# A change to a kernel

A Trainium2 kernel in Tile for eight cores. Each change is traced through the code before it is run; then its result is given, and at the end why.

## The inputs

From the reference program:

~~~python
D_MODEL = 1024
BATCH = 1
SEQ = 256
DEPTH = 1
DIFF_HEADS = D_MODEL // 256
DIFF_QK_DIM = 64
DIFF_V_DIM = 2 * DIFF_QK_DIM
DIFF_WIDTH = DIFF_HEADS * DIFF_V_DIM
MOBA_HEADS = D_MODEL // 128
MOBA_HEAD_DIM = 64
MOBA_WIDTH = MOBA_HEADS * MOBA_HEAD_DIM
MOBA_BLOCK = 256
MOBA_TOPK = 3
MIX_WIDTH = DIFF_WIDTH + MOBA_WIDTH
Q_BLOCK = 128
DIFF_QK_COLS = DIFF_HEADS * 2 * DIFF_QK_DIM
IN_COLS = 2 * DIFF_QK_COLS + DIFF_WIDTH + 3 * MOBA_WIDTH
REL_BUCKETS = 32
REL_MAX_DIST = 128
N_BIAS_COLS = 2 * DIFF_HEADS + MOBA_HEADS
PEER_HEADS = 8
PEER_NKEYS = 128
PEER_N_EXPERTS = PEER_NKEYS * PEER_NKEYS
PEER_KEY_DIM = 128
PEER_TOPK = 16
PEER_CHUNK = 128
NORM_EPS = 1e-6
NEG_INF = -1e30
kernel_name = 'hymba_diffattn_moba_peer_block'
_drawn_inputs = setup_float32
def setup_float32(seed: int = 0) -> dict:
    key = jax.random.key(0)
    ks = jax.random.split(key, 18)
    D = D_MODEL
    f32 = jnp.float32
    nrm = lambda k, shape, s: jax.random.normal(k, shape, f32) * s
    return {
        'x': nrm(ks[0], (BATCH, SEQ, D), 1.0),
        'c': nrm(ks[1], (BATCH, D), 1.0),
        'rel_bias': nrm(ks[2], (REL_BUCKETS, N_BIAS_COLS), 0.5),
        'w_ada': nrm(ks[3], (DEPTH, D, 6 * D), D ** -0.5),
        'b_ada': nrm(ks[4], (DEPTH, 6 * D), 0.02),
        'norm1_g': 1.0 + nrm(ks[5], (DEPTH, D), 0.05),
        'w_in': nrm(ks[6], (DEPTH, D, IN_COLS), D ** -0.5),
        'diff_lambda': nrm(ks[7], (DEPTH, 4, DIFF_QK_DIM), 0.1),
        'diff_subln_g': 1.0 + nrm(ks[8], (DEPTH, DIFF_V_DIM), 0.05),
        'w_out': nrm(ks[9], (DEPTH, MIX_WIDTH, D), MIX_WIDTH ** -0.5),
        'norm2_g': 1.0 + nrm(ks[10], (DEPTH, D), 0.05),
        'peer_wq': nrm(ks[11], (DEPTH, D, PEER_HEADS * 2 * PEER_KEY_DIM), D ** -0.5),
        'peer_keys': nrm(ks[12], (DEPTH, PEER_HEADS, 2, PEER_NKEYS, PEER_KEY_DIM), PEER_KEY_DIM ** -0.5),
        'peer_u': nrm(ks[13], (DEPTH, PEER_N_EXPERTS, D), D ** -0.5),
        'peer_v': nrm(ks[14], (DEPTH, PEER_N_EXPERTS, D), PEER_HEADS ** -0.5),
        'final_g': 1.0 + nrm(ks[15], (D,), 0.05),
    }
def setup_float32(seed=0):
    import zlib
    import numpy as np
    out = dict(_drawn_inputs(seed))
    spreads = {}
    factors = {}
    for name, (base, spread) in spreads.items():
        noise = np.random.default_rng([zlib.crc32(name.encode()), seed]).standard_normal(out[name].shape)
        drawn = base * np.exp(spread * noise) if base else spread * noise
        out[name] = __import__('jax').numpy.asarray(drawn.astype(out[name].dtype))
    for name, factor in factors.items():
        out[name] = (out[name] * factor).astype(out[name].dtype)
    return out
def setup_inputs():
    return {k: jnp.asarray(v).astype(jnp.bfloat16) for k, v in setup_float32(0).items()}
~~~

## The kernel

This version passes the check below. Parts that the changes do not touch are left out, as marked.

~~~python
import math
import ml_dtypes
import numpy as np
import concourse.bass as bass
from concourse import mybir
BF = mybir.dt.bfloat16
F32 = mybir.dt.float32
I32 = mybir.dt.int32
U32 = mybir.dt.uint32
U16 = mybir.dt.uint16
ALU = mybir.AluOpType
ACT = mybir.ActivationFunctionType
AX = mybir.AxisListType
EPS = 1e-6
CORES = ("core_a", "core_b", "hbm")
def input_shard_spec():
    return {
        "c": (None, CORES),
        "w_ada": (None, CORES, None),
        "w_out": (None, None, CORES),
        "peer_wq": (None, None, CORES),
        "peer_keys": (None, CORES, None, None, None),
        "peer_u": (None, CORES, None),
        "peer_v": (None, CORES, None),
        "final_g": (CORES,),
    }
def _bucket(n):
    n = np.asarray(n)
    nf = np.maximum(n, 1).astype(np.float32)
    large = 16 + (np.log(nf / np.float32(16)) / np.float32(math.log(8.0)) * np.float32(16)).astype(np.int32)
    return np.where(n < 16, n, np.minimum(large, 31))
# ... lines 32 to 53 left out
def kernel(tc, ins, outs):
    nc = tc.nc
    v, a, g, pe, sp = nc.vector, nc.scalar, nc.gpsimd, nc.tensor, nc.sync
# ... lines 57 to 61 left out
    def after(x, y):
        tc.add_manual_dep(
            x.ins, y.ins.name,
            mybir.DependencyInfo(mybir.DependencyClass.Sync, mybir.DependencyReason.DATA),
            reason="issue order of loads",
        )
    from contextlib import ExitStack
    with ExitStack() as st:
        P = st.enter_context(tc.sbuf_pool(name="sb", bufs=1))
        UP = st.enter_context(tc.sbuf_pool(name="up", bufs=4))
        PS = st.enter_context(tc.psum_pool(name="ps", bufs=1))
        DR = st.enter_context(tc.tile_pool(name="dr", bufs=1, space=bass.MemoryType.DRAM))
        shares = {"xt": "sA", "O10": "sA", "xn": "sB", "O20": "sB", "wqT": "sC", "O11": "sC",
                  "xT": "sD", "O21": "sD", "wada": "sE", "Ag": "sE", "hT": "sF", "WA0": "sF", "win": "sG", "WA1": "sG",
                  "dg": "sH", "ot0": "sH", "junk2": "sI", "ot1": "sI", "rb": "sJ", "rs2": "sJ",
                  "wq": "sK", "h2n": "sK", "wS1": "sK", "wk": "sM", "wS0": "sM",
                  "oc": "sN", "g2b": "sN", "pr": "sO", "yS0": "sO", "wo": "sP", "yS1": "sP", "spk0": "spk", "spk1": "spk", "sp20": "sp2", "sp21": "sp2"}
        def T(shape, dt, name):
            return P.tile(shape, dt, name=name, tag=shares.get(name, name))
        def mm_ps(shape=(128, 512), dt=F32):
            return PS.tile(list(shape), dt, tag="mm", bufs=4, name="mm")
        def tr_ps(shape=(128, 1024), dt=BF):
            return PS.tile(list(shape), dt, tag="tr", bufs=2, name="tr")
        E = mybir.EngineType
        st.enter_context(tc.manual_schedule(engines={E.PE, E.DVE, E.Activation, E.Pool, E.SP}))
        mp1 = T([128, 16], F32, "mp1"); mr1 = T([128, 8, 16], F32, "mr1")
        mp2 = T([128, 32], F32, "mp2"); mr2 = T([128, 8, 32], F32, "mr2")
        atT = T([128, 256], BF, "atT"); atA = T([128, 8, 256], BF, "atA")
        x1b = T([128, 256], BF, "x1b"); x1A = T([128, 8, 256], BF, "x1A")
        ssS = T([1, 256], F32, "ssS"); ssA = T([8, 256], F32, "ssA")
        eS = [T([48, 8, 16], BF, f"eS{t}") for t in range(2)]
        eR = [T([128, 3, 16], BF, f"eR{t}") for t in range(2)]
        wS = [None, None]
        wR = [T([128, 8, 16, 16], BF, f"wR{t}") for t in range(2)]
        yS = [None, None]
        yR = [T([128, 8, 128], BF, f"yR{t}") for t in range(2)]
        fS = [T([128, 66], I32, f"fS{t}") for t in range(2)]
        fR = [T([128, 8, 66], I32, f"fR{t}") for t in range(2)]
        shared = [mr1, mr2, atA, x1A, ssA, *eR, *wR, *yR, *fR]
        cc = st.enter_context(tc.collective(
            replica_groups=[list(range(8))], shared_outs=[s[:] for s in shared], sems=len(shared)))
        sem_of = {id(s): cc.sems[i] for i, s in enumerate(shared)}
        def xchg(dst, src, dst_ap=None, src_ap=None, **pat):
            s = sem_of[id(dst)]
            d = dst[:] if dst_ap is None else dst_ap
            inc = cc.remote_dma_broadcast_einops(d, src[:] if src_ap is None else src_ap, remote_sem=s, **pat)
            cc.wait_inc(s, inc, acquire=[dst[:]])
        AG = dict(repeat="R p f -> S p R f")
        blob = T([128, 640], BF, "blob")
# ... lines 111 to 113 left out
        xt = T([128, 2, 1024], BF, "xt")
        wada = T([128, 6144], BF, "wada")
        a.dma_start(out=ccol[:], in_=ins["c"].rearrange("o p -> p o"))
        a.dma_start(out=relx[0:32, :], in_=ins["rel_bias"][:, :])
        a.preload_act_table_set("natural_log_exp_and_others")
        for t in range(2):
            sp.dma_start(out=xt[:, t, :], in_=ins["x"][0, t * 128:(t + 1) * 128, :])
        sp.dma_start(out=blob[:], in_=blob_d[:, :])
        sp.dma_start(out=wada[:, 0:2048], in_=ins["w_ada"][0, :, 0:2048])
# ... lines 123 to 126 left out
        pid = sp.partition_id()
        sel = T([16, 2], BF, "sel")
        sp.dma_start(out=sel[:], in_=sel_d[bass.ds(pid, 1), :, :].rearrange("o a b -> (o a) b"))
# ... lines 130 to 132 left out
        L = {}
        def load_win(j):
            L["win", j] = sp.dma_start(out=win[:, j, :, :], in_=wview[:, :, bass.ds(cb + j * 512, 128)])
        load_win(0)
        flg = T([128, 18], F32, "flg")
        sp.dma_start(out=flg[:], in_=flags_d[bass.ds(pid, 1), :].broadcast_to([128, 18]))
        lamt = T([128, 4, 64], BF, "lamt")
        g.dma_start(out=lamt[:], in_=ins["diff_lambda"].rearrange("o a b -> o (a b)").broadcast_to([128, 256]).rearrange("p (a b) -> p a b", a=4))
        subc = T([128, 1], BF, "subc")
        g.dma_start(out=subc[:], in_=ins["diff_subln_g"].rearrange("o p -> p o"))
        idn = blob[:, 0:128]
# ... lines 144 to 152 left out
        qz = T([128, 2, 256], BF, "qz"); v.memset(qz[:], 0.0)
        warm = T([128, 512], BF, "warm"); v.memset(warm[:], 0.0)
        lnh = T([128, 1], F32, "lnh"); v.memset(lnh[:], math.log(0.5))
        def keep_clock(n):
            for _ in range(n):
                pe.matmul(PS.tile([128, 512], F32, tag="y", bufs=2, name="y")[:], warm[:, 0:128], warm[:], start=True, stop=True)
# ... lines 159 to 168 left out
        v.scalar_tensor_tensor(junk2[:], xt[:, 1, :], 1.0, xt[:, 1, :], ALU.mult, ALU.mult, accum_out=ss1[:, 1:2])
        def rstd(t, n, dst, ssum):
            a.activation(dst, ssum, ACT.Ln, bias=epsc[0:dst.shape[0], :], scale=1.0 / n)
            a.activation(dst, dst, ACT.Exp, bias=0.0, scale=-0.5)
        xn = T([128, 2, 1024], BF, "xn")
        pxt = []
        def norm_x(t):
            rstd(t, 1024, rs1[:, t:t + 1], ss1[:, t:t + 1])
            v.tensor_scalar(xn[:, t, :], xt[:, t, :], rs1[:, t:t + 1], None, ALU.mult)
        def transpose_x(t):
            pt = tr_ps()
            for k in range(8):
                pe.transpose(pt[:, k * 128:(k + 1) * 128], xn[:, t, k * 128:(k + 1) * 128], idn)
            pxt.append(pt)
        rc = T([128, 64], F32, "rc")
        m1 = T([16, 384], BF, "m1"); m2 = T([2, 384], BF, "m2")
        xT = T([128, 8, 256], BF, "xT")
        norm_x(0)
        pb = mm_ps()
        pe.matmul(pb[0:16, 0:384], relx[:], oneh, start=True, stop=True)
        a.copy(m1[:], pb[0:16, 0:384])
        norm_x(1)
        keep_clock(1)
        transpose_x(0)
        pm = mm_ps()
        for j in range(16):
            pe.matmul(pm[:, j:j + 1], wada[:, j * 128:(j + 1) * 128], cs[:], start=True, stop=True)
        a.copy(xT[:, :, 0:128], pxt[0][:].rearrange("p (k c) -> p k c", k=8))
        send1 = v.tensor_copy(mp1[:], pm[:, 0:16])
        xchg(mr1, mp1, **AG)
        transpose_x(1)
        pw2 = mm_ps()
        pe.matmul(pw2[0:2, 0:384], sel[:], m1[:], start=True, stop=True)
        a.copy(m2[:], pw2[0:2, 0:384])
        prow = mm_ps((128, 1024), BF)
        pe.transpose(prow[:, 0:64], rows[:], idn[0:64, 0:64])
        v.tensor_copy(xT[:, :, 128:256], pxt[1][:].rearrange("p (k c) -> p k c", k=8))
        v.tensor_copy(rc[:], prow[:, 0:64])
        scr = DR.tile([2 * 384], BF, name="scr")
        bt = T([128, 2, 256], BF, "bt")
        load_win(1)
        after(L["win", 1], send1)
        sp.dma_start(out=scr[:].rearrange("(m i) -> m i", m=2), in_=m2[:])
        load_win(2)
        win_ap = scr[0:767].unsqueeze(0)
        sp.dma_start(out=bt[:], in_=bass.AP(tensor=win_ap.tensor, offset=win_ap.offset, ap=[[1, 128], [384, 2], [1, 256]]))
        for q in range(2):
            c0 = 2048 + q * 2048
            sp.dma_start(out=wada[:, c0:c0 + 2048], in_=ins["w_ada"][0, :, c0:c0 + 2048])
        wq = T([128, 8, 256], BF, "wq")
        L["wq"] = sp.dma_start(out=wq[:], in_=ins["peer_wq"][0].rearrange("(k p) c -> p k c", p=128))
        keys = T([128, 2, 128], BF, "keys")
        sp.dma_start(out=keys[:], in_=ins["peer_keys"][0, 0].rearrange("s n d -> n s d"))
        wo = T([128, 8, 128], BF, "wo")
        sp.dma_start(out=wo[:], in_=ins["w_out"][0].rearrange("(k p) c -> p k c", p=128))
        xs = T([128, 2, 128], BF, "xs")
        sp.dma_start(out=xs[:], in_=ins["x"][0].rearrange("(t p) c -> p t c", p=128)[:, :, bass.ds(pid * 128, 128)])
        uview = ins["peer_u"][0].rearrange("(k p) c -> p k c", p=128)
        Uc = []
        def load_u(j):
            u = UP.tile([128, 2, 1024], BF, name="uc")
            L["u", j] = sp.dma_start(out=u[:], in_=uview[:, 2 * j:2 * j + 2, :])
            Uc.append(u)
        load_u(0)
        fgb = T([128, 128], BF, "fgb")
        g.dma_start(out=fgb[:], in_=ins["final_g"][:].unsqueeze(0).broadcast_to([128, 128]))
        mod1 = T([128, 16], F32, "mod1")
        v.tensor_reduce(mod1[:], mr1[:].rearrange("p r j -> p j r"), AX.X, ALU.add)
        v.tensor_tensor(mod1[:], mod1[:], rc[:, 0:16], ALU.add)
        gs1 = T([128, 8], F32, "gs1")
        v.scalar_tensor_tensor(gs1[:], mod1[:, 8:16], 1.0, rc[:, 48:56], ALU.add, ALU.mult)
        hT = T([128, 8, 256], BF, "hT")
        kT = T([128, 256], BF, "kT"); vt = T([128, 2, 128], BF, "vt")
        for k in range(8):
            if k in (2, 5, 7):
                a.activation(hT[:, k, :], xT[:, k, :], ACT.Identity, bias=mod1[:, k:k + 1], scale=gs1[:, k:k + 1])
            else:
                v.tensor_scalar(hT[:, k, :], xT[:, k, :], gs1[:, k:k + 1], mod1[:, k:k + 1], ALU.mult, ALU.add)
        keep_clock(2)
        pqk = [mm_ps(), mm_ps()]
        for j in range(2):
            for k in range(8):
                pe.matmul(pqk[j][:, 0:256], win[:, j, k, :], hT[:, k, :], start=(k == 0), stop=(k == 7))
        a.mul(qz[64:128, 1, :], pqk[0][64:128, 0:256], 0.125)
        a.mul(qz[0:64, 0, :], pqk[0][0:64, 0:256], 0.125)
        lprod = T([128, 2, 64], F32, "lprod"); lsum = T([128, 2], F32, "lsum")
        lv = lamt[:].rearrange("p (u w) d -> p u w d", u=2)
        v.tensor_tensor(lprod[:], lv[:, :, 0, :], lv[:, :, 1, :], ALU.mult)
        v.tensor_reduce(lsum[:], lprod[:], AX.X, ALU.add)
        a.activation(lsum[:], lsum[:], ACT.Exp)
        v.tensor_copy(kT[:], pqk[1][:, 0:256])
        pv = mm_ps()
        def v_proj(t):
            for k in range(8):
                pe.matmul(pv[:, t * 128:(t + 1) * 128], hT[:, k, t * 128:(t + 1) * 128], win[:, 2, k, :],
                          start=(k == 0), stop=(k == 7))
        v_proj(0)
        nm = T([128, 2, 2], F32, "nm"); Z = T([128, 2, 2], F32, "Z")
        pr = T([128, 2, 2, 256], BF, "pr")
        def logits(qt, m, dst):
            W = 256 if qt else 128
            pe.matmul(dst, flip, bt[:, m, 256 - W:256], start=True, stop=False)
            pe.matmul(dst, qz[:, m, qt * 128:(qt + 1) * 128], kT[:, 0:W], start=False, stop=True)
        def exps(qt, m, src):
            a.activation(pr[:, qt, m, 0:src.shape[-1]], src, ACT.Exp, bias=nm[:, qt, m:m + 1], scale=1.0,
                         accum_out=Z[:, qt, m:m + 1])
        for m in range(2):
            lg = mm_ps()
            logits(1, m, lg[:, 0:256])
            v.tensor_reduce(nm[:, 1, m:m + 1], lg[:, 0:256], AX.X, ALU.max, negate=True)
            exps(1, m, lg[:, 0:256])
        lg = mm_ps()
        lv0 = lg[:, 0:256].rearrange("p (m k) -> p m k", m=2)
        for m in range(2):
            logits(0, m, lv0[:, m, :])
        v.tensor_reduce(nm[:, 0, :], lv0, AX.X, ALU.max, negate=True)
        for m in range(2):
            exps(0, m, lv0[:, m, :])
        v_proj(1)
        v.tensor_copy(vt[:], pv[:, 0:256].rearrange("p (t c) -> p t c", t=2))
        nlam = T([128, 1], F32, "nlam")
        v.scalar_tensor_tensor(nlam[:], lsum[:, 1:2], -0.2, lsum[:, 0:1], ALU.add, ALU.subtract)
        alp = T([128, 2, 2], F32, "alp")
        av = alp[:].rearrange("p n m -> p (n m)")
        v.scalar_tensor_tensor(av, flg[:, 4:8], nlam[:], flg[:, 0:4], ALU.mult, ALU.add)
        gcol = T([128, 1], F32, "gcol")
        v.tensor_scalar(gcol[:], subc[:], 0.8, None, ALU.mult)
        v.tensor_scalar(gcol[:], gcol[:], flg[:, 8:9], flg[:, 9:10], ALU.mult, ALU.add)
        nf = T([128, 1], F32, "nf")
        v.tensor_scalar(nf[:], flg[:, 8:9], -0.5, None, ALU.mult)
        kyT = T([128, 2, 128], BF, "kyT"); wqT = T([128, 2, 1024], BF, "wqT"); wk = T([128, 8, 256], BF, "wk")
        def wq_transpose(s, eng):
            pw = tr_ps()
            for k in range(8):
                pe.transpose(pw[:, k * 128:(k + 1) * 128], wq[:, k, s * 128:(s + 1) * 128], idn)
            (a.copy if eng is a else v.tensor_copy)(wqT[:, s, :], pw[:])
        def key_transpose():
            pky = mm_ps((128, 1024), BF)
            for s in range(2):
                pe.transpose(pky[:, s * 128:(s + 1) * 128], keys[:, s, :], idn)
            a.copy(kyT[:], pky[:, 0:256].rearrange("p (s n) -> p s n", s=2))
        def wk_fold(kk, eng):
            pw = PS.tile([128, 512], F32, tag="y", bufs=2, name="y")
            for k in range(2 * kk, 2 * kk + 2):
                for s in range(2):
                    o = (k - 2 * kk) * 256 + s * 128
                    pe.matmul(pw[:, o:o + 128], wqT[:, s, k * 128:(k + 1) * 128], kyT[:, s, :], start=True, stop=True)
            (a.copy if eng is a else v.tensor_copy)(wk[:, 2 * kk:2 * kk + 2, :].rearrange("p k c -> p (k c)"), pw[:])
        UT = T([128, 16, 8, 128], BF, "UT")
        def u_transpose(e, eng, early=False):
            pu = PS.tile([128, 1024], BF, tag="y", bufs=2, name="yt") if early else tr_ps()
            for k in range(8):
                pe.transpose(pu[:, k * 128:(k + 1) * 128], Uc[e // 2][:, e % 2, k * 128:(k + 1) * 128], idn)
            (a.copy if eng is a else v.tensor_copy)(UT[:, e, :, :].rearrange("p k c -> p (k c)"), pu[:])
        rz = T([128, 2, 2], F32, "rz")
        cf = T([128, 2, 2, 2], F32, "cf")
        pT = T([128, 6, 128], BF, "pT")
        po = {}
        oc = T([128, 2, 2, 2, 64], F32, "oc")
        oa = T([128, 2, 128], F32, "oa")
        ocv = oc[:].rearrange("p t n m c -> p t n (m c)")
        so = T([128, 2], F32, "so")
        order = {1: [(0, 0), (0, 1), (1, 0), (1, 1)], 0: [(0, 0), (1, 0)]}
        pps = {}
        def p_transpose(qt):
            pp = tr_ps()
            for i, (n, kt) in enumerate(order[qt]):
                pe.transpose(pp[:, i * 128:(i + 1) * 128], pr[:, qt, n, kt * 128:(kt + 1) * 128], idn)
            o, w = (0, 4) if qt else (4, 2)
            (v.tensor_copy if qt else a.copy)(pT[:, o:o + w, :], pp[:, 0:w * 128].rearrange("p (i c) -> p i c", i=w))
        def coef(qt):
            v.reciprocal(rz[:, qt, :], Z[:, qt, :])
            v.tensor_tensor(cf[:, qt, :, :], rz[:, qt, :].unsqueeze(2).broadcast_to([128, 2, 2]), alp[:], ALU.mult)
        def p_v(qt):
            base = 0 if qt else 4
            po[qt] = mm_ps()
            pov = po[qt][:, 0:256].rearrange("p (n c) -> p n c", n=2)
            for n in range(2):
                its = [(base + i, kt) for i, (n_, kt) in enumerate(order[qt]) if n_ == n]
                for j, (i, kt) in enumerate(its):
                    pe.matmul(pov[:, n, :], pT[:, i, :], vt[:, kt, :], start=(j == 0), stop=(j == len(its) - 1))
        def mix_o(qt):
            v.tensor_tensor(oc[:, qt].rearrange("p n m c -> p (n m) c"),
                            po[qt][:, 0:256].rearrange("p (x c) -> p x c", c=64),
                            cf[:, qt].rearrange("p n m -> p (n m)").unsqueeze(2).broadcast_to([128, 4, 64]), ALU.mult)
            v.tensor_tensor(oa[:, qt, :], ocv[:, qt, 0, :], ocv[:, qt, 1, :], ALU.add)
            v.scalar_tensor_tensor(junk[:, qt * 128:(qt + 1) * 128], oa[:, qt, :], 1.0, oa[:, qt, :], ALU.mult, ALU.mult,
                                   accum_out=so[:, qt:qt + 1])
        p_transpose(1)
        p_transpose(0)
# ... lines 359 to 362 left out
        p_v(0)
        mix_o(0)
        pm2 = mm_ps()
        for j in range(32):
            pe.matmul(pm2[:, j:j + 1], wada[:, (16 + j) * 128:(17 + j) * 128], cs[:], start=True, stop=True)
        v.tensor_copy(mp2[:], pm2[:, 0:32])
        xchg(mr2, mp2, **AG)
        xsT = T([128, 256], F32, "xsT")
        pxs = mm_ps((128, 1024), BF)
        keep_clock(3)
        for t in range(2):
            pe.transpose(pxs[:, t * 128:(t + 1) * 128], xs[:, t, :], idn)
        a.activation(so[:], so[:], ACT.Ln, bias=epsc[:], scale=1.0 / 128)
        a.activation(so[:], so[:], ACT.Exp, bias=0.0, scale=nf[:])
        on = T([128, 2, 128], BF, "on")
        pon = tr_ps()
        for t in range(2):
            v.tensor_scalar(on[:, t, :], oa[:, t, :], so[:, t:t + 1], None, ALU.mult)
            pe.transpose(pon[:, t * 128:(t + 1) * 128], on[:, t, :], idn)
        send2 = v.tensor_scalar(atT[:], pon[:, 0:256], gcol[:], None, ALU.mult)
        xchg(atA, atT, **AG)
        load_u(1)
        after(L["u", 1], send2)
        load_u(2)
        key_transpose()
        wq_transpose(0, a)
        wq_transpose(1, a)
        mod2 = T([128, 32], F32, "mod2")
        v.tensor_reduce(mod2[:], mr2[:].rearrange("p r j -> p j r"), AX.X, ALU.add)
        v.tensor_tensor(mod2[:], mod2[:], rc[:, 16:48], ALU.add)
        gs2 = T([128, 8], F32, "gs2")
        v.scalar_tensor_tensor(gs2[:], mod2[:, 16:24], 1.0, rc[:, 56:64], ALU.add, ALU.mult)
        sh2 = mod2[:, 8:16]
        sh2b = T([128, 8], BF, "sh2b")
        own8 = T([128, 2, 8], F32, "own8"); own = T([128, 2], F32, "own")
        v.tensor_tensor(own8[:, 0, :], mod2[:, 0:8], flg[:, 10:18], ALU.mult)
        v.tensor_tensor(own8[:, 1, :], gs2[:], flg[:, 10:18], ALU.mult)
        v.tensor_reduce(own[:], own8[:], AX.X, ALU.add)
        g1o, gs2o = own[:, 0:1], own[:, 1:2]
        g12 = T([128, 1], F32, "g12")
        v.tensor_tensor(g12[:], g1o, gs2o, ALU.mult)
        v.tensor_copy(xsT[:], pxs[:, 0:256])
        xsg = T([128, 256], F32, "xsg")
        v.tensor_scalar(xsg[:], xsT[:], gs2o, None, ALU.mult)
        v.tensor_copy(sh2b[:], sh2)
        px = mm_ps()
        for s in range(8):
            kc = (s % 2) * 4 + s // 2
            pe.matmul(px[:, 0:256], wo[:, kc, :], atA[:, s, :], start=(s == 0), stop=(s == 7))
        x1f = T([128, 256], F32, "x1f"); sq = T([128, 256], BF, "sq")
        v.scalar_tensor_tensor(x1b[:], px[:, 0:256], g12[:], xsg[:], ALU.mult, ALU.add)
        xchg(x1A, x1b, **AG)
        v.scalar_tensor_tensor(x1f[:], px[:, 0:256], g1o, xsT[:], ALU.mult, ALU.add)
        wk_fold(0, a)
        wk_fold(1, a)
        a.activation(sq[:], x1f[:], ACT.Square)
        wk_fold(2, v)
        pss = mm_ps()
        pe.matmul(pss[0:1, 0:256], onc[:, 0:1], sq[:], start=True, stop=True)
        wk_fold(3, a)
        swk = T([1, 256], BF, "swk")
        psw = mm_ps()
        for k in range(8):
            pe.matmul(psw[0:1, 0:256], sh2b[:, k:k + 1], wk[:, k, :], start=(k == 0), stop=(k == 7))
        send4 = v.tensor_copy(ssS[:], pss[0:1, 0:256])
        xchg(ssA, ssS, repeat="R p f -> S (R p) f")
        a.copy(swk[:], psw[0:1, 0:256])
        u_transpose(0, v)
        u_transpose(1, a)
        idf = T([128, 128], F32, "idf"); v.tensor_copy(idf[:], idn)
        load_u(3)
        after(L["u", 3], send4)
        load_u(4)
        V = T([128, 16, 1024], BF, "V")
        vview = ins["peer_v"][0].rearrange("(k p) c -> p k c", p=128)
        prev = [L["u", 4]]
        def load_v(j):
            L["v", j] = sp.dma_start(out=V[:, 2 * j:2 * j + 2, :], in_=vview[:, 2 * j:2 * j + 2, :])
            after(L["v", j], prev[-1])
            prev.append(L["v", j])
        load_v(0)
        load_v(1)
        for j in range(5, 8):
            load_u(j)
            load_v(j - 3)
        for j in range(5, 8):
            load_v(j)
        g2b = T([128, 1024], BF, "g2b")
        dg = T([128, 8, 128], BF, "dg")
        for k in range(8):
            g.tensor_scalar(dg[:, k, :], idn, mod2[:, 24 + k:25 + k], None, ALU.mult)
        prs = mm_ps()
        pe.matmul(prs[:, 0:256], on8[:], ssA[:], start=True, stop=True)
        prc = mm_ps()
        for t in range(2):
            pe.matmul(prc[:, t:t + 1], ssA[:, t * 128:(t + 1) * 128], on8[:, 0:1], start=True, stop=True)
        lnr = T([128, 256], F32, "lnr"); rs2 = T([128, 256], BF, "rs2")
        std = T([1, 256], BF, "std")
        a.activation(lnr[:], prs[:, 0:256], ACT.Ln, bias=epsc[:], scale=1.0 / 1024)
        a.activation(rs2[:], lnr[:], ACT.Exp, bias=0.0, scale=-0.5)
        a.activation(std[:], lnr[0:1, :], ACT.Exp, bias=0.0, scale=0.5)
        rsh = T([128, 2], F32, "rsh")
        a.activation(rsh[:], prc[:, 0:2], ACT.Ln, bias=epsc[:], scale=1.0 / 1024)
        a.activation(rsh[:], rsh[:], ACT.Exp, bias=lnh[:], scale=-0.5)
        ps_s = [mm_ps(), mm_ps()]
        for t in range(2):
            for k in range(8):
# ... lines 470 to 482 left out
        NCD = 60
# ... lines 484 to 547 left out
        def build_o(t):
            O1 = T([128, 128, 16], BF, f"O1{t}"); O2 = T([128, 128, 16], BF, f"O2{t}")
            Os[t] = (O1, O2)
            def bc(q):
                return eR[t][:, q, :].unsqueeze(1).broadcast_to([128, 128, 16])
            v.tensor_tensor(O2[:], iof[:], bc(1), ALU.is_equal)
            v.tensor_tensor(O2[:], O2[:], bc(2), ALU.mult)
            v.tensor_tensor(O1[:], iof[:], bc(0), ALU.is_equal)
        def build_w(t, eng):
            O1, O2 = Os[t]
            wS[t] = T([128, 8, 16, 16], BF, f"wS{t}")
            wv = wS[t][:].rearrange("p c a j -> p (c a) j")
            for b in range(4):
                pw = PS.tile([128, 512], F32, tag="y", bufs=2, name="y")
                for j in range(4):
                    pe.matmul(pw[:, j * 128:(j + 1) * 128], O2[:, :, 4 * b + j], O1[:, :, 4 * b + j], start=True, stop=True)
                src = pw[:].rearrange("p (j i) -> p i j", j=4)
                (a.copy if eng is a else v.tensor_copy)(wv[:, :, 4 * b:4 * b + 4], src)
                if b < 3:
                    yield
            xchg(wR[t], wS[t], dst_ap=wR[t][:].rearrange("p c a j -> p c (a j)"),
                 src_ap=wS[t][:].rearrange("p c a j -> p c (a j)"), rearrange="R p S f -> S p R f")
        Ag = T([128, 16, 256], BF, "Ag")
        def u_part(e):
            pu = mm_ps()
            for k in range(8):
                pe.matmul(pu[:, 0:256], UT[:, e, k, :], h2T[:, k, :], start=(k == 0), stop=(k == 7))
            a.activation(Ag[:, e, :], pu[:, 0:256], ACT.Gelu)
        r0, r1 = route(0), route(1)
        w0, w1 = build_w(0, a), build_w(1, v)
        def unit(e):
            if e + 3 < 16:
                u_transpose(e + 3, a)
            u_part(e)
        def done(gen):
            for _ in gen:
                pass
        def gate_row(hh):
            pg = mm_ps()
            pe.matmul(pg[:], onc[:], dg[:, 4 * hh:4 * hh + 4, :].rearrange("p k c -> p (k c)"), start=True, stop=True)
            a.copy(g2b[:, hh * 512:(hh + 1) * 512], pg[:])
        u_transpose(2, a)
        next(r0)
        unit(0)
        unit(1)
        next(r0)
        next(r1)
        next(r0)
        for e in range(2, 6):
            unit(e)
        next(r1)
        next(r0)
        done(r0)
        unit(6)
        gate_row(0)
        unit(7)
        next(r1)
        unit(8)
        gate_row(1)
        unit(9)
        next(r1)
        done(r1)
        build_o(0)
        build_o(1)
        unit(10)
        unit(11)
        next(w0)
        next(w0)
        unit(12)
        next(w0)
        unit(13)
        done(w0)
        unit(14)
        next(w1)
        next(w1)
        unit(15)
        next(w1)
        done(w1)
        WA = [T([128, 16, 128], BF, f"WA{t}") for t in range(2)]
        py = {}
        a.preload_act_table_set("natural_log_exp_and_others")
        def weigh(t):
            for q in range(4):
                es = slice(4 * q, 4 * q + 4)
                v.tensor_tensor(WA[t][:, es, :].rearrange("p e (c j) -> p e c j", c=8),
                                Ag[:, es, t * 128:(t + 1) * 128].rearrange("p e (c j) -> p e c j", c=8),
                                wR[t][:, :, es, :].rearrange("p c e j -> p e c j"), ALU.mult)
        def v_part(t, c0, n):
            if c0 == 0:
                yS[t] = T([128, 8, 128], BF, f"yS{t}")
            if t == 0:
                p = PS.tile([128, 512], F32, tag="y", bufs=2, name="y")
            else:
                p = tr_ps((128, 512), F32)
            for e in range(16):
                pe.matmul(p[:, 0:n], WA[t][:, e, :], V[:, e, c0:c0 + n], start=(e == 0), stop=(e == 15))
            v.tensor_tensor(yS[t][:].rearrange("p c d -> p (c d)")[:, c0:c0 + n], p[:, 0:n], g2b[:, c0:c0 + n], ALU.mult)
        p2s = {}
        def sum_x(t):
            p2s[t] = mm_ps()
            pe.matmul(p2s[t][:, 0:128], x1f[:, t * 128:(t + 1) * 128], idf[:], start=True, stop=False)
        def sum_y(t):
            p2 = p2s[t]
            for s in range(8):
                pe.matmul(p2[:, 0:128], idn, yR[t][:, s, :], start=False, stop=(s == 7))
            a.activation(junk[:, 0:128], p2[:, 0:128], ACT.Square, accum_out=fS[t][:, 64:65].bitcast(F32))
            v.tensor_tensor(fS[t][:].bitcast(BF)[:, 0:128], p2[:, 0:128], fgb[:], ALU.mult)
            xchg(fR[t], fS[t], **AG)
        def finish(t):
            tot = T([128, 1], F32, f"tot{t}")
            v.tensor_reduce(tot[:], fR[t][:].bitcast(F32)[:, :, 64:65].rearrange("p r o -> p o r"), AX.X, ALU.add)
            a.activation(tot[:], tot[:], ACT.Ln, bias=epsc[:], scale=1.0 / 1024)
            a.activation(tot[:], tot[:], ACT.Exp, bias=0.0, scale=-0.5)
            ot = T([128, 8, 128], BF, f"ot{t}")
            v.tensor_scalar(ot[:], fR[t][:].bitcast(BF)[:, :, 0:128], tot[:], None, ALU.mult)
            sp.dma_start(out=out[0, t * 128:(t + 1) * 128, :], in_=ot[:].rearrange("p r d -> p (r d)"))
        for t in range(2):
            v.memset(fS[t][:, 65:66], 0)
        weigh(0)
        weigh(1)
        v_part(0, 0, 512)
        v_part(0, 512, 512)
        xchg(yR[0], yS[0], rearrange="R p S f -> S p R f")
        sum_x(0)
        sum_x(1)
        v_part(1, 0, 512)
        sum_y(0)
        v_part(1, 512, 256)
        v_part(1, 768, 256)
        xchg(yR[1], yS[1], rearrange="R p S f -> S p R f")
        finish(0)
        sum_y(1)
        finish(1)
~~~

## The check

Each version is built for the chip and then run in the instruction-level simulator with its race detector on. The run must end, and the outputs must be finite and agree with the reference within bounds. A version can fail by a data race, a semaphore race, a deadlock, NaN or inf, wrong values, a read of memory that it has not written, or a refusal by the build. The simulator fills memory that was never written with NaN and refuses most reads of bytes that still belong to an earlier tile. Tile gives a tile its slot at its first write; tiles of one tag take their slots in the order in which the code first writes them, while other ready work may be reordered; a deadlock over slots is found when the kernel is built.

## Change 1, to the kernel above

~~~diff
--- before.py
+++ after.py
@@ -85,7 +85,8 @@
         E = mybir.EngineType
         st.enter_context(tc.manual_schedule(engines={E.PE, E.DVE, E.Activation, E.Pool, E.SP}))
         mp1 = T([128, 16], F32, "mp1"); mr1 = T([128, 8, 16], F32, "mr1")
-        mp2 = T([128, 32], F32, "mp2"); mr2 = T([128, 8, 32], F32, "mr2")
+        mp2 = T([128, 24], F32, "mp2"); mr2 = T([128, 8, 24], F32, "mr2")
+        mp3 = T([128, 8], F32, "mp3"); mr3 = T([128, 8, 8], F32, "mr3")
         atT = T([128, 256], BF, "atT"); atA = T([128, 8, 256], BF, "atA")
         x1b = T([128, 256], BF, "x1b"); x1A = T([128, 8, 256], BF, "x1A")
         ssS = T([1, 256], F32, "ssS"); ssA = T([8, 256], F32, "ssA")
@@ -97,7 +98,7 @@
         yR = [T([128, 8, 128], BF, f"yR{t}") for t in range(2)]
         fS = [T([128, 66], I32, f"fS{t}") for t in range(2)]
         fR = [T([128, 8, 66], I32, f"fR{t}") for t in range(2)]
-        shared = [mr1, mr2, atA, x1A, ssA, *eR, *wR, *yR, *fR]
+        shared = [mr1, mr2, mr3, atA, x1A, ssA, *eR, *wR, *yR, *fR]
         cc = st.enter_context(tc.collective(
             replica_groups=[list(range(8))], shared_outs=[s[:] for s in shared], sems=len(shared)))
         sem_of = {id(s): cc.sems[i] for i, s in enumerate(shared)}
@@ -196,33 +197,24 @@
         a.copy(xT[:, :, 0:128], pxt[0][:].rearrange("p (k c) -> p k c", k=8))
         send1 = v.tensor_copy(mp1[:], pm[:, 0:16])
         xchg(mr1, mp1, **AG)
-        transpose_x(1)
         pw2 = mm_ps()
         pe.matmul(pw2[0:2, 0:384], sel[:], m1[:], start=True, stop=True)
-        a.copy(m2[:], pw2[0:2, 0:384])
         prow = mm_ps((128, 1024), BF)
         pe.transpose(prow[:, 0:64], rows[:], idn[0:64, 0:64])
+        transpose_x(1)
+        v.tensor_copy(m2[:], pw2[0:2, 0:384])
+        v.tensor_copy(rc[:], prow[:, 0:64])
         v.tensor_copy(xT[:, :, 128:256], pxt[1][:].rearrange("p (k c) -> p k c", k=8))
-        v.tensor_copy(rc[:], prow[:, 0:64])
         scr = DR.tile([2 * 384], BF, name="scr")
         bt = T([128, 2, 256], BF, "bt")
+        sp.dma_start(out=scr[:].rearrange("(m i) -> m i", m=2), in_=m2[:])
         load_win(1)
         after(L["win", 1], send1)
-        sp.dma_start(out=scr[:].rearrange("(m i) -> m i", m=2), in_=m2[:])
-        load_win(2)
         win_ap = scr[0:767].unsqueeze(0)
         sp.dma_start(out=bt[:], in_=bass.AP(tensor=win_ap.tensor, offset=win_ap.offset, ap=[[1, 128], [384, 2], [1, 256]]))
-        for q in range(2):
-            c0 = 2048 + q * 2048
-            sp.dma_start(out=wada[:, c0:c0 + 2048], in_=ins["w_ada"][0, :, c0:c0 + 2048])
-        wq = T([128, 8, 256], BF, "wq")
-        L["wq"] = sp.dma_start(out=wq[:], in_=ins["peer_wq"][0].rearrange("(k p) c -> p k c", p=128))
-        keys = T([128, 2, 128], BF, "keys")
-        sp.dma_start(out=keys[:], in_=ins["peer_keys"][0, 0].rearrange("s n d -> n s d"))
-        wo = T([128, 8, 128], BF, "wo")
-        sp.dma_start(out=wo[:], in_=ins["w_out"][0].rearrange("(k p) c -> p k c", p=128))
-        xs = T([128, 2, 128], BF, "xs")
-        sp.dma_start(out=xs[:], in_=ins["x"][0].rearrange("(t p) c -> p t c", p=128)[:, :, bass.ds(pid * 128, 128)])
+        load_win(2)
+        for c0, c1 in ((2048, 4096), (4096, 5120)):
+            sp.dma_start(out=wada[:, c0:c1], in_=ins["w_ada"][0, :, c0:c1])
         uview = ins["peer_u"][0].rearrange("(k p) c -> p k c", p=128)
         Uc = []
         def load_u(j):
@@ -230,6 +222,14 @@
             L["u", j] = sp.dma_start(out=u[:], in_=uview[:, 2 * j:2 * j + 2, :])
             Uc.append(u)
         load_u(0)
+        xs = T([128, 2, 128], BF, "xs")
+        sp.dma_start(out=xs[:], in_=ins["x"][0].rearrange("(t p) c -> p t c", p=128)[:, :, bass.ds(pid * 128, 128)])
+        wq = T([128, 8, 256], BF, "wq")
+        L["wq"] = sp.dma_start(out=wq[:], in_=ins["peer_wq"][0].rearrange("(k p) c -> p k c", p=128))
+        keys = T([128, 2, 128], BF, "keys")
+        sp.dma_start(out=keys[:], in_=ins["peer_keys"][0, 0].rearrange("s n d -> n s d"))
+        wo = T([128, 8, 128], BF, "wo")
+        sp.dma_start(out=wo[:], in_=ins["w_out"][0].rearrange("(k p) c -> p k c", p=128))
         fgb = T([128, 128], BF, "fgb")
         g.dma_start(out=fgb[:], in_=ins["final_g"][:].unsqueeze(0).broadcast_to([128, 128]))
         mod1 = T([128, 16], F32, "mod1")
@@ -246,23 +246,32 @@
                 v.tensor_scalar(hT[:, k, :], xT[:, k, :], gs1[:, k:k + 1], mod1[:, k:k + 1], ALU.mult, ALU.add)
         keep_clock(2)
         pqk = [mm_ps(), mm_ps()]
-        for j in range(2):
-            for k in range(8):
+        for k in (0, 1, 3, 2, 4, 6, 5, 7):
+            for j in range(2):
                 pe.matmul(pqk[j][:, 0:256], win[:, j, k, :], hT[:, k, :], start=(k == 0), stop=(k == 7))
-        a.mul(qz[64:128, 1, :], pqk[0][64:128, 0:256], 0.125)
-        a.mul(qz[0:64, 0, :], pqk[0][0:64, 0:256], 0.125)
         lprod = T([128, 2, 64], F32, "lprod"); lsum = T([128, 2], F32, "lsum")
         lv = lamt[:].rearrange("p (u w) d -> p u w d", u=2)
         v.tensor_tensor(lprod[:], lv[:, :, 0, :], lv[:, :, 1, :], ALU.mult)
         v.tensor_reduce(lsum[:], lprod[:], AX.X, ALU.add)
         a.activation(lsum[:], lsum[:], ACT.Exp)
+        nlam = T([128, 1], F32, "nlam")
+        v.scalar_tensor_tensor(nlam[:], lsum[:, 1:2], -0.2, lsum[:, 0:1], ALU.add, ALU.subtract)
+        alp = T([128, 2, 2], F32, "alp")
+        av = alp[:].rearrange("p n m -> p (n m)")
+        v.scalar_tensor_tensor(av, flg[:, 4:8], nlam[:], flg[:, 0:4], ALU.mult, ALU.add)
+        gcol = T([128, 1], F32, "gcol")
+        v.tensor_scalar(gcol[:], subc[:], 0.8, None, ALU.mult)
+        v.tensor_scalar(gcol[:], gcol[:], flg[:, 8:9], flg[:, 9:10], ALU.mult, ALU.add)
+        nf = T([128, 1], F32, "nf")
+        v.tensor_scalar(nf[:], flg[:, 8:9], -0.5, None, ALU.mult)
+        a.mul(qz[64:128, 1, :], pqk[0][64:128, 0:256], 0.125)
+        a.mul(qz[0:64, 0, :], pqk[0][0:64, 0:256], 0.125)
         v.tensor_copy(kT[:], pqk[1][:, 0:256])
         pv = mm_ps()
         def v_proj(t):
             for k in range(8):
                 pe.matmul(pv[:, t * 128:(t + 1) * 128], hT[:, k, t * 128:(t + 1) * 128], win[:, 2, k, :],
                           start=(k == 0), stop=(k == 7))
-        v_proj(0)
         nm = T([128, 2, 2], F32, "nm"); Z = T([128, 2, 2], F32, "Z")
         pr = T([128, 2, 2, 256], BF, "pr")
         def logits(qt, m, dst):
@@ -284,18 +293,9 @@
         v.tensor_reduce(nm[:, 0, :], lv0, AX.X, ALU.max, negate=True)
         for m in range(2):
             exps(0, m, lv0[:, m, :])
+        v_proj(0)
         v_proj(1)
         v.tensor_copy(vt[:], pv[:, 0:256].rearrange("p (t c) -> p t c", t=2))
-        nlam = T([128, 1], F32, "nlam")
-        v.scalar_tensor_tensor(nlam[:], lsum[:, 1:2], -0.2, lsum[:, 0:1], ALU.add, ALU.subtract)
-        alp = T([128, 2, 2], F32, "alp")
-        av = alp[:].rearrange("p n m -> p (n m)")
-        v.scalar_tensor_tensor(av, flg[:, 4:8], nlam[:], flg[:, 0:4], ALU.mult, ALU.add)
-        gcol = T([128, 1], F32, "gcol")
-        v.tensor_scalar(gcol[:], subc[:], 0.8, None, ALU.mult)
-        v.tensor_scalar(gcol[:], gcol[:], flg[:, 8:9], flg[:, 9:10], ALU.mult, ALU.add)
-        nf = T([128, 1], F32, "nf")
-        v.tensor_scalar(nf[:], flg[:, 8:9], -0.5, None, ALU.mult)
         kyT = T([128, 2, 128], BF, "kyT"); wqT = T([128, 2, 1024], BF, "wqT"); wk = T([128, 8, 256], BF, "wk")
         def wq_transpose(s, eng):
             pw = tr_ps()
@@ -315,11 +315,15 @@
                     pe.matmul(pw[:, o:o + 128], wqT[:, s, k * 128:(k + 1) * 128], kyT[:, s, :], start=True, stop=True)
             (a.copy if eng is a else v.tensor_copy)(wk[:, 2 * kk:2 * kk + 2, :].rearrange("p k c -> p (k c)"), pw[:])
         UT = T([128, 16, 8, 128], BF, "UT")
-        def u_transpose(e, eng, early=False):
-            pu = PS.tile([128, 1024], BF, tag="y", bufs=2, name="yt") if early else tr_ps()
+        def u_transpose(e, eng, in_y=False, bank=tr_ps):
+            pu = PS.tile([128, 1024], BF, tag="y", bufs=2, name="yt") if in_y else bank((128, 1024), BF)
             for k in range(8):
                 pe.transpose(pu[:, k * 128:(k + 1) * 128], Uc[e // 2][:, e % 2, k * 128:(k + 1) * 128], idn)
-            (a.copy if eng is a else v.tensor_copy)(UT[:, e, :, :].rearrange("p k c -> p (k c)"), pu[:])
+            dst = UT[:, e, :, :].rearrange("p k c -> p (k c)")
+            if eng is None:
+                return dst, pu
+            (a.copy if eng is a else v.tensor_copy)(dst, pu[:])
+        early = []
         rz = T([128, 2, 2], F32, "rz")
         cf = T([128, 2, 2, 2], F32, "cf")
         pT = T([128, 6, 128], BF, "pT")
@@ -363,22 +367,25 @@
         p_v(0)
         mix_o(0)
         pm2 = mm_ps()
-        for j in range(32):
+        for j in range(24):
             pe.matmul(pm2[:, j:j + 1], wada[:, (16 + j) * 128:(17 + j) * 128], cs[:], start=True, stop=True)
-        v.tensor_copy(mp2[:], pm2[:, 0:32])
+        v.tensor_copy(mp2[:], pm2[:, 0:24])
         xchg(mr2, mp2, **AG)
         xsT = T([128, 256], F32, "xsT")
         pxs = mm_ps((128, 1024), BF)
-        keep_clock(3)
-        for t in range(2):
-            pe.transpose(pxs[:, t * 128:(t + 1) * 128], xs[:, t, :], idn)
+        for e in range(2):
+            early.append(u_transpose(e, None, e == 0, mm_ps))
+        keep_clock(2)
         a.activation(so[:], so[:], ACT.Ln, bias=epsc[:], scale=1.0 / 128)
         a.activation(so[:], so[:], ACT.Exp, bias=0.0, scale=nf[:])
         on = T([128, 2, 128], BF, "on")
         pon = tr_ps()
+        v.tensor_scalar(on[:, 0, :], oa[:, 0, :], so[:, 0:1], None, ALU.mult)
+        a.activation(on[:, 1, :], oa[:, 1, :], ACT.Copy, bias=0.0, scale=so[:, 1:2])
         for t in range(2):
-            v.tensor_scalar(on[:, t, :], oa[:, t, :], so[:, t:t + 1], None, ALU.mult)
             pe.transpose(pon[:, t * 128:(t + 1) * 128], on[:, t, :], idn)
+        for t in range(2):
+            pe.transpose(pxs[:, t * 128:(t + 1) * 128], xs[:, t, :], idn)
         send2 = v.tensor_scalar(atT[:], pon[:, 0:256], gcol[:], None, ALU.mult)
         xchg(atA, atT, **AG)
         load_u(1)
@@ -387,9 +394,12 @@
         key_transpose()
         wq_transpose(0, a)
         wq_transpose(1, a)
-        mod2 = T([128, 32], F32, "mod2")
+        for dst, pu in early:
+            a.copy(dst, pu[:])
+        keep_clock(2)
+        mod2 = T([128, 24], F32, "mod2")
         v.tensor_reduce(mod2[:], mr2[:].rearrange("p r j -> p j r"), AX.X, ALU.add)
-        v.tensor_tensor(mod2[:], mod2[:], rc[:, 16:48], ALU.add)
+        v.tensor_tensor(mod2[:], mod2[:], rc[:, 16:40], ALU.add)
         gs2 = T([128, 8], F32, "gs2")
         v.scalar_tensor_tensor(gs2[:], mod2[:, 16:24], 1.0, rc[:, 56:64], ALU.add, ALU.mult)
         sh2 = mod2[:, 8:16]
@@ -413,44 +423,43 @@
         v.scalar_tensor_tensor(x1b[:], px[:, 0:256], g12[:], xsg[:], ALU.mult, ALU.add)
         xchg(x1A, x1b, **AG)
         v.scalar_tensor_tensor(x1f[:], px[:, 0:256], g1o, xsT[:], ALU.mult, ALU.add)
+        a.activation(sq[:], x1f[:], ACT.Square)
         wk_fold(0, a)
         wk_fold(1, a)
-        a.activation(sq[:], x1f[:], ACT.Square)
-        wk_fold(2, v)
         pss = mm_ps()
         pe.matmul(pss[0:1, 0:256], onc[:, 0:1], sq[:], start=True, stop=True)
-        wk_fold(3, a)
+        send4 = v.tensor_copy(ssS[:], pss[0:1, 0:256])
+        xchg(ssA, ssS, repeat="R p f -> S (R p) f")
+        wk_fold(2, v)
+        wk_fold(3, v)
         swk = T([1, 256], BF, "swk")
         psw = mm_ps()
         for k in range(8):
             pe.matmul(psw[0:1, 0:256], sh2b[:, k:k + 1], wk[:, k, :], start=(k == 0), stop=(k == 7))
-        send4 = v.tensor_copy(ssS[:], pss[0:1, 0:256])
-        xchg(ssA, ssS, repeat="R p f -> S (R p) f")
         a.copy(swk[:], psw[0:1, 0:256])
-        u_transpose(0, v)
-        u_transpose(1, a)
         idf = T([128, 128], F32, "idf"); v.tensor_copy(idf[:], idn)
         load_u(3)
         after(L["u", 3], send4)
+        sp.dma_start(out=wada[:, 5120:6144], in_=ins["w_ada"][0, :, 5120:6144])
         load_u(4)
         V = T([128, 16, 1024], BF, "V")
         vview = ins["peer_v"][0].rearrange("(k p) c -> p k c", p=128)
-        prev = [L["u", 4]]
+        prev = [L["u", 3], L["u", 4]]
         def load_v(j):
             L["v", j] = sp.dma_start(out=V[:, 2 * j:2 * j + 2, :], in_=vview[:, 2 * j:2 * j + 2, :])
-            after(L["v", j], prev[-1])
+            after(L["v", j], prev[-2])
             prev.append(L["v", j])
         load_v(0)
         load_v(1)
         for j in range(5, 8):
             load_u(j)
+            prev.append(L["u", j])
             load_v(j - 3)
         for j in range(5, 8):
             load_v(j)
         g2b = T([128, 1024], BF, "g2b")
         dg = T([128, 8, 128], BF, "dg")
-        for k in range(8):
-            g.tensor_scalar(dg[:, k, :], idn, mod2[:, 24 + k:25 + k], None, ALU.mult)
+        mod3 = T([128, 8], F32, "mod3")
         prs = mm_ps()
         pe.matmul(prs[:, 0:256], on8[:], ssA[:], start=True, stop=True)
         prc = mm_ps()
@@ -573,11 +582,18 @@
             for k in range(8):
                 pe.matmul(pu[:, 0:256], UT[:, e, k, :], h2T[:, k, :], start=(k == 0), stop=(k == 7))
             a.activation(Ag[:, e, :], pu[:, 0:256], ACT.Gelu)
+        WA = [T([128, 16, 128], BF, f"WA{t}") for t in range(2)]
+        def weigh(t, q0=0, q1=4):
+            for q in range(q0, q1):
+                es = slice(4 * q, 4 * q + 4)
+                v.tensor_tensor(WA[t][:, es, :].rearrange("p e (c j) -> p e c j", c=8),
+                                Ag[:, es, t * 128:(t + 1) * 128].rearrange("p e (c j) -> p e c j", c=8),
+                                wR[t][:, :, es, :].rearrange("p c e j -> p e c j"), ALU.mult)
         r0, r1 = route(0), route(1)
         w0, w1 = build_w(0, a), build_w(1, v)
         def unit(e):
-            if e + 3 < 16:
-                u_transpose(e + 3, a)
+            if e + 5 < 16:
+                u_transpose(e + 5, a)
             u_part(e)
         def done(gen):
             for _ in gen:
@@ -588,50 +604,56 @@
             a.copy(g2b[:, hh * 512:(hh + 1) * 512], pg[:])
         u_transpose(2, a)
         next(r0)
+        u_transpose(3, a)
+        u_transpose(4, a)
         unit(0)
         unit(1)
+        pm3 = mm_ps()
+        for j in range(8):
+            pe.matmul(pm3[:, j:j + 1], wada[:, (40 + j) * 128:(41 + j) * 128], cs[:], start=True, stop=True)
+        a.copy(mp3[:], pm3[:, 0:8])
+        xchg(mr3, mp3, **AG)
         next(r0)
         next(r1)
         next(r0)
         for e in range(2, 6):
             unit(e)
+        v.tensor_reduce(mod3[:], mr3[:].rearrange("p r j -> p j r"), AX.X, ALU.add)
+        v.tensor_tensor(mod3[:], mod3[:], rc[:, 40:48], ALU.add)
+        for k in range(8):
+            g.tensor_scalar(dg[:, k, :], idn, mod3[:, k:k + 1], None, ALU.mult)
         next(r1)
         next(r0)
         done(r0)
         unit(6)
-        gate_row(0)
         unit(7)
         next(r1)
         unit(8)
-        gate_row(1)
         unit(9)
         next(r1)
         done(r1)
         build_o(0)
         build_o(1)
-        unit(10)
-        unit(11)
         next(w0)
         next(w0)
+        unit(10)
+        next(w0)
+        done(w0)
+        unit(11)
+        gate_row(0)
         unit(12)
-        next(w0)
+        gate_row(1)
         unit(13)
-        done(w0)
-        unit(14)
         next(w1)
         next(w1)
-        unit(15)
+        unit(14)
+        weigh(0, 0, 3)
         next(w1)
         done(w1)
-        WA = [T([128, 16, 128], BF, f"WA{t}") for t in range(2)]
+        unit(15)
+        weigh(0, 3, 4)
         py = {}
         a.preload_act_table_set("natural_log_exp_and_others")
-        def weigh(t):
-            for q in range(4):
-                es = slice(4 * q, 4 * q + 4)
-                v.tensor_tensor(WA[t][:, es, :].rearrange("p e (c j) -> p e c j", c=8),
-                                Ag[:, es, t * 128:(t + 1) * 128].rearrange("p e (c j) -> p e c j", c=8),
-                                wR[t][:, :, es, :].rearrange("p c e j -> p e c j"), ALU.mult)
         def v_part(t, c0, n):
             if c0 == 0:
                 yS[t] = T([128, 8, 128], BF, f"yS{t}")
@@ -663,7 +685,6 @@
             sp.dma_start(out=out[0, t * 128:(t + 1) * 128, :], in_=ot[:].rearrange("p r d -> p (r d)"))
         for t in range(2):
             v.memset(fS[t][:, 65:66], 0)
-        weigh(0)
         weigh(1)
         v_part(0, 0, 512)
         v_part(0, 512, 512)
@@ -673,8 +694,8 @@
         v_part(1, 0, 512)
         sum_y(0)
         v_part(1, 512, 256)
+        finish(0)
         v_part(1, 768, 256)
         xchg(yR[1], yS[1], rearrange="R p S f -> S p R f")
-        finish(0)
         sum_y(1)
         finish(1)
~~~

### Trace

1. Hunks in order.
   - `mp2`/`mr2` shrink to 24 columns. New `mp3` [128,8] and `mr3` [128,8,8]; `shared` gains one entry, so one more semaphore.
   - Front: `pw2` and `prow` go ahead of `transpose_x(1)`, and `m2` is copied by DVE. SP loads are reordered, and wada is loaded as 2048:4096 and 4096:5120.
   - QKV: the k order becomes 0,1,3,2,4,6,5,7 with j inner. nlam/alp/gcol/nf move up and `v_proj(0)` moves down.
   - `u_transpose` gets `in_y`, `bank` and `eng=None`. Rows 0 and 1 are parked in one "y" and one "mm" bank.
   - `pm2` has 24 columns, `on[:,1]` goes to ACT, and the `pxs` transposes come later.
   - `sq`/`ssS` go earlier, wada 5120:6144 loads late, `prev` uses index -2, and `mod3` replaces columns 24:32 of `mod2`.
   - `WA`/`weigh` move up. Unit lookahead is 5, `pm3` and xchg `mr3` follow `unit(1)`, and gate rows, w0/w1, `weigh(0)` and `finish(0)` move.

2. Column arithmetic. `pm2` reads wada blocks 16..39, columns 2048..5119, and both pieces are loaded. `pm3` reads blocks 40..47, columns 5120..6143, loaded by `wada[:, 5120:6144]`. `mod2` adds `rc[:, 16:40]` and `mod3` adds `rc[:, 40:48]`; together these are the old 16:48. Uses of `mod2` stop at 24, and `dg` now takes `mod3[:, k:k+1]`. Every column has a writer.

3. New exchange. `shared` holds 6+8=14 tiles, and `sem_of` is built from the same list, so `mr3` has its own semaphore. `xchg(mr3, mp3, **AG)` has `mr1`'s pattern with f=8. Its reader, `v.tensor_reduce(mod3[:], mr3...)`, comes after it in code and is covered by `acquire=[dst[:]]`. Space: `mr2` loses 8*8*4=256 bytes and `mr3` adds 256; `mp3` and `mod3` offset `mp2` and `mod2`.

4. Front. `m2` is written by DVE from `pw2[0:2]`, which is legal PSUM to SBUF. `sp.dma_start(out=scr...)` follows that copy, and the `bt` read follows the scr write. Its last index is 127+384+255=766, inside 768. `load_win(1)` waits on `send1`, which precedes `m2` on DVE, so SP has no cycle.

5. QKV accumulation. `pqk[0]` and `pqk[1]` are separate bank-sized tiles. k=0 is issued first with start and k=7 last with stop in each, so interleaving j does not let one `first_mm` clear the other's bits. The Trainium skill's PSUM page puts the cleared region at the bank times the quadrants. Both `v_proj` groups share `pv`, but group 0 closes before group 1's start, and cleared bits leave data in place. The first write of `pv` now follows three `lg` tiles. The third `lg` needs a `pqk` slot, released by the qz/kT copies that precede the logits by dependency. nlam reads `lsum` after the ACT Exp; `flg` and `subc` are loaded earlier.

6. Parked transposes. Does the held "y" slot stop `keep_clock(2)`? Row 0 holds one of two y slots until `a.copy(dst, pu[:])`, after `wq_transpose(1, a)`. Slots come from a free pool, so both warm matmuls can pass through the other slot, which has no reader to wait for. In "mm", `pm2` is freed by `mp2`'s copy; row 1 and `pxs` are held; `pky` takes another slot and is freed by ACT. That leaves room for `px`. ACT runs kyT, two wqT copies, then the two parked copies, and PE needs none of the parked slots for those. Uc[0] is loaded by `load_u(0)` first. No cycle.

7. `a.activation(on[:, 1, :], oa[:, 1, :], ACT.Copy, bias=0.0, scale=so[:, 1:2])`: the skill's ScalarE page allows a [128,1] pointer scale and puts copy in every table set. `so` comes from the Exp just before it, and Tile orders that read. Both halves of `on` are written before the PE transposes.

8. Loads. `prev` starts [u3,u4]: v0 waits u3, v1 waits u4, v2 waits v1, v3 waits v2, v4 waits v3, v5 waits u7, v6 waits v4, v7 waits v5. All are earlier on SP. `load_u(4)` needs rows 0,1 (parked early), u5 needs rows 2,3, u6 needs row 5 in `unit(0)`, and u7 needs row 7 in `unit(2)`. The late wada piece sits ahead of u4, so `pm3`'s data does not wait on u6 or u7.

9. Tag sE. `"wada": "sE", "Ag": "sE"` with one buffer. `Ag` is first written in `unit(0)` by `a.activation(Ag[:, e, :], ...)`, but `pm3` reads wada after `unit(1)`. Is this a deadlock over the slot? ACT's Gelu 0 must wait for wada's release, thus for the `pm3` matmuls on PE. Before them PE has transpose 5, part 0, transpose 6, part 1. Transpose 6 needs a tr slot: row 4's copy, and row 5's, sit before Gelu 0 on ACT. Part 1 reads UT row 1, copied long before.

10. `pm3` needs an mm slot without Gelu 0. Live candidates are pu0, pu1 and `ps_s[0]`, `ps_s[1]`. The ps_s readers are in left-out lines (484 to 547, route). `next(r0)` stands before `unit(0)`, and any DVE readers run without waiting on ACT's Gelu, so a printed cycle does not appear. A slot whose release comes later in the code than the next first write also occurs for `load_u(5)`, written in code before row 2's transpose, and there the releasing engine simply runs on. Gelu 0 is delayed until `pm3` finishes, then writes `Ag`, with wada's last reads ordered before it.

11. mod3 path. `a.copy(mp3[:], ...)` follows Gelu 1, and no core's `pm3` depends on `mr3`. DVE's mod3 reduce waits for all cores, each of which sends before its own reduce. Pool writes `dg` after `mod3`; `gate_row(0)` and `gate_row(1)` follow in code and fill `g2b` before `v_part`. `ot0` takes sH after `gate_row(1)`'s read.

12. Tail. Transposes: rows 0,1 early; 2,3,4 explicit; units 0..10 give 5..15; each row is written before its `u_part`. `next(w0)` twice, once, then `done(w0)` covers b=0..3 and the xchg; w1 likewise. `weigh(0, 0, 3)` reads `Ag` rows 0..11 after `unit(11)` and `wR[0]` after w0's xchg; q=3 follows `unit(15)`. DVE may stall there with w1 copies behind it, but every core's w0 send precedes w1, so no ring forms. WA0/WA1 take sF/sG, where hT and win were last read in `v_proj`. `finish(0)` before `v_part(1, 768, 256)` waits on `fR[0]`, sent by `sum_y(0)`, which is earlier on every core.

13. Weighing. No certain fault was found. The riskiest access is the late wada read against `Ag` in sE; it closes because nothing printed on PE before `pm3` needs Gelu 0. The residue is the mm slot held by left-out readers. The forecast is a pass.

Verdict before the run: it passes the check (chance of passing: 77 in 100).

### Result

The version passed the check.

## Why change 1 passed

A near version deadlocked:

~~~text
concourse.bass_interp.DeadlockException: Deadlock detected!
Tile y_467 (needed by I-468, InstMatmult from kernel.py::159) is waiting for a slot of tag 'y' (without tag= or offset=, a tile's tag is its name) of pool 'ps' (bufs=2); all of that tag's slots are held by yt_449, yt_458.
If the tiles on a line above must be live at the same time, raise bufs= for their tag or give some of them another tag.
Core 0, ins I-470, InstMatmult from kernel.py::159 deadlocked waiting for instruction I-468, InstMatmult from kernel.py::159 to start in instruction I-470
[cut]
~~~

From that version to this one:

~~~diff
--- before.py
+++ after.py
@@ -316,6 +316,6 @@
             (a.copy if eng is a else v.tensor_copy)(wk[:, 2 * kk:2 * kk + 2, :].rearrange("p k c -> p (k c)"), pw[:])
         UT = T([128, 16, 8, 128], BF, "UT")
-        def u_transpose(e, eng, early=False):
-            pu = PS.tile([128, 1024], BF, tag="y", bufs=2, name="yt") if early else tr_ps()
+        def u_transpose(e, eng, in_y=False, bank=tr_ps):
+            pu = PS.tile([128, 1024], BF, tag="y", bufs=2, name="yt") if in_y else bank((128, 1024), BF)
             for k in range(8):
                 pe.transpose(pu[:, k * 128:(k + 1) * 128], Uc[e // 2][:, e % 2, k * 128:(k + 1) * 128], idn)
@@ -375,5 +375,5 @@
         pxs = mm_ps((128, 1024), BF)
         for e in range(2):
-            early.append(u_transpose(e, None, True))
+            early.append(u_transpose(e, None, e == 0, mm_ps))
         keep_clock(2)
         a.activation(so[:], so[:], ACT.Ln, bias=epsc[:], scale=1.0 / 128)
~~~

The place that could most easily break is PSUM slots around the two parked transposes. `early.append(u_transpose(e, None, e == 0, mm_ps))` puts row 0 in a "y" tile and row 1 in an "mm" tile. Both stay live until `a.copy(dst, pu[:])`, which stands after the atA exchange and the wq transposes.

In between, `keep_clock(2)` writes "y" tiles of its own, and that tag has `bufs=2`. The near version passed `True` for both rows. Its message says `y_467` waits while "all of that tag's slots are held by yt_449, yt_458". Its waiting matmul is on PE. The later PE work that leads to the parked copies is queued behind it: the key and wq transposes, whose ACT copies stand before the parked copies on ACT, so the copies cannot come.

With `e == 0`, one "y" slot stays free, and the warm matmuls use it in turn because nothing reads their result. The rule: tiles live together may not take every slot of a tag that earlier-queued work still needs when the work that frees them is queued behind it or depends on it.

In "mm" the parked row and `pxs` are two of four. The next tile there is `pky`, whose ACT copy precedes the parked copies and needs neither of them, so that tag does not close a cycle either. The run confirms both.

On a chip. No chip run of this version is shown, and a pass in the simulator leaves that open.

The trace in hindsight. The forecast was right. Step 6 decided it: it asked about the held "y" slot and closed it with the other slot. Step 12 says "units 0..10 give 5..15; each row is written before its `u_part`", which holds. Step 9 names the PE order before `pm3` as "transpose 5, part 0, transpose 6, part 1", which also holds. Step 8 says "All are earlier on SP", true for each pair listed. Step 10 rested on the left-out readers of `ps_s` and on route; the pass settles that the "mm" slots there close no cycle, and that `Ag` taking wada's slot after the `pm3` reads is buildable.

To carry over. When a change parks PSUM tiles for a later copy, count the slots of each tag they occupy against every tile of that tag first written before the copy, warm-up matmuls included.
